# Two-layer transformer trunk with two attention branches and routed expert MLPs

A Trainium2 kernel in Tile, and a series of changes to it. Each change is traced through the code, then its result is given.

The kernel runs two layers over 512 tokens, held as four tiles of 128 rows: projections, two attention branches, a merge, routing to 32 experts, and a gated per-layer product. The weights of a `Stream` pass through hand-placed 8 KiB arena slots: a DMA writes the raw chunk, ScalarE copies it to a hi half in another slot, and the low half is written over the raw bytes, after which `mm3` multiplies in three matmuls. Routing builds ranks and places with matmuls in PSUM; the expert loop of 17 units gathers the rows of every unit but the first from `td`, multiplies each unit's rows by chunks from `we` and scatters results to `ybuf`. Pool tiles share slots by tag, and Tile places the waits that order the engines. Arena slots are reused in the order of the code, so a load into a slot has to stand after the last read of what the slot held.

## The inputs

The reference program's inputs, by name, type and shape:

~~~text
x: float32 [1, 512, 1024]
p: float32 [2, 1, 512, 256]
positions: int32 [1, 512]
g_mix: float32 [2, 1024]
w_in: float32 [2, 1024, 5120]
lam_q1: float32 [2, 64]
lam_k1: float32 [2, 64]
lam_q2: float32 [2, 64]
lam_k2: float32 [2, 64]
g_subln: float32 [2, 128]
w_br_a: float32 [2, 512, 1024]
w_br_b: float32 [2, 512, 1024]
w_o: float32 [2, 1024, 1024]
g_ffn: float32 [2, 1024]
w_router_group: float32 [2, 1024, 4]
b_router_group: float32 [2, 4]
w_router_expert: float32 [2, 1024, 32]
b_router_expert: float32 [2, 32]
w_exp_gate: float32 [2, 32, 1024, 256]
w_exp_up: float32 [2, 32, 1024, 256]
w_exp_down: float32 [2, 32, 256, 1024]
g_ple: float32 [2, 1024]
w_ple: float32 [2, 256, 1024]
w_ple_gate: float32 [2, 1024, 1024]
g_final: float32 [1024]
~~~

## The kernel

This version passes the check below. Parts that the changes do not touch are left out, as marked.

~~~python
import math
from contextlib import ExitStack
import numpy as np
import concourse.bass as bass
import concourse.tile as tile
from concourse import mybir
from concourse.bass import ds
from concourse._compat import with_exitstack
F32 = mybir.dt.float32
F32R = mybir.dt.float32r
BF = mybir.dt.bfloat16
I32 = mybir.dt.int32
AF = mybir.ActivationFunctionType
OP = mybir.AluOpType
AX = mybir.AxisListType
PSUM = bass.MemoryType.PSUM
DRAM = bass.MemoryType.DRAM
L = 2
S = 512
D = 1024
NT = S // 128
KT = D // 128
EPS = 1e-6
NG = 4
EG = 8
NE = NG * EG
HID = 256
CAP = 64
NP = NE // 2
BIG = 2048.0
NEG = -1e30
INV_FREQ = [1.0, 0.1939227432012558, 0.03760603070259094, 0.007292664609849453,
            0.0014142135623842478, 0.00027424818836152554, 5.3182957344688475e-05,
            1.0313385246263351e-05]
PAIRED = [(0, 0), (0, 1), (1, 0), (1, 1), (0, 2), (1, 2), (0, 3), (1, 3)]
PARTS = [(0, 2), (2, 1), (3, 1)]
EXPERT_SLOTS = [0, 1, 2, 3, 15, 16, 11, 12, 10, 6, 17, 18, 5, 4, 9, 7, 8, 20]
EARLY_FREE = {10, 5, 11, 12}
LAST_FREE = {10, 6, 4, 9, 5, 7, 8, 11, 12}
SPILL_AT = 8
# ... lines 41 to 49 left out
    def __init__(self, hi, lo):
        self.hi, self.lo = hi, lo
    def __getitem__(self, key):
        return Pair(self.hi[key], self.lo[key])
@with_exitstack
def trunk(ctx: ExitStack, tc: tile.TileContext, a, out):
    nc = tc.nc
    const = ctx.enter_context(tc.tile_pool(name="const", bufs=1))
    base = -(-nc.sbuf_base // 64) * 64
    nc.alloc_sbuf_tensor("arena", [128, 19 * 2048], F32, align_bytes=64)
    taken = [0]
    ps = ctx.enter_context(tc.tile_pool(name="ps", bufs=1, space=PSUM))
    dram = ctx.enter_context(tc.tile_pool(name="dram", bufs=1, space=DRAM))
    td = dram.tile([S, D], F32, name="td")
    xd = dram.tile([S, D], F32, name="xd")
    ybuf = dram.tile([2 * S, D], F32, name="ybuf")
    odd = [False]
    places = [None]
    def at(i, shape, dt, name):
        taken[0] += 1
        return nc.alloc_sbuf_tensor_at(f"{name}{taken[0]}", shape, dt, offset=base + int(i * 8192)).ap()
    def place(i):
        if odd[0] and i < 4:
            return i + 15
        return i - 15 if odd[0] and 14 < i < 19 else i
    def slot(i, shape, dt, name):
        if i == 20:
            return places[0].tile(shape, dt, name=name, tag="s20", bufs=1)
        return at(place(i), shape, dt, name)
    def p_proj():
        return ps.tile([128, 512], F32, name="proj", tag="proj", bufs=2)
    def p_z():
        return ps.tile([128, 512], F32, name="z", tag="z", bufs=4)
    def p_av():
        return ps.tile([128, 512], F32, name="av", tag="av", bufs=2)
    def mm3(o, lhs, rhs, start, stop, **kw):
        nc.tensor.matmul(o, lhs.hi, rhs.hi, start=start, stop=False, **kw)
        nc.tensor.matmul(o, lhs.hi, rhs.lo, start=False, stop=False, **kw)
        return nc.tensor.matmul(o, lhs.lo, rhs.hi, start=False, stop=stop, **kw)
    def mm(o, lhs, rhs, n):
        for k in range(n):
            mm3(o, lhs(k), rhs(k), k == 0, k == n - 1)
    def warm(n):
        p = p_z()
        for i in range(n):
            last = nc.tensor.matmul(p, onesb, onesb[:, None, :].to_broadcast([128, 4, 128]), start=True, stop=True)
        return last
    def f(ap):
        return ap.bitcast(F32)
    split_lo = [None]
    def split(src, dst, scale=None, eng=nc.vector):
        if scale is None:
            r = nc.scalar.activation(dst.hi, src, AF.Copy)
            split_lo[0] = eng.tensor_tensor(dst.lo, src, f(dst.hi), op=OP.subtract)
        else:
            r = nc.scalar.activation(dst.hi, src, AF.Copy, scale=scale)
            split_lo[0] = nc.vector.scalar_tensor_tensor(dst.lo, src, scale, f(dst.hi), op0=OP.mult, op1=OP.subtract)
        return r
# ... lines 108 to 115 left out
    temp = tmpc.enter_context(tc.tile_pool(name="temp", bufs=1, side="right"))
    ident = const.tile([128, 128], F32, name="ident")
# ... lines 118 to 120 left out
    identb = const.tile([128, 128], BF, name="identb")
    nc.vector.tensor_copy(identb, ident)
    scr = temp.tile([128, 128], F32, name="scr")
    nc.vector.memset(scr, -1.0)
    negones = const.tile([128, 128], F32R, name="negones")
    nc.vector.tensor_copy(negones, scr)
    scr2 = temp.tile([128, 128], F32, name="scr2")
    nc.gpsimd.affine_select(scr2, scr, pattern=[[-1, 128]], compare_op=OP.is_ge, fill=0.0,
                            base=0, channel_multiplier=1)
    negtri = const.tile([128, 128], F32R, name="negtri")
    nc.vector.tensor_copy(negtri, scr2)
    ones = temp.tile([128, 128], F32, name="ones")
    nc.vector.memset(ones, 1.0)
    onesb = const.tile([128, 128], BF, name="onesb")
    nc.vector.memset(onesb, 1.0)
    later = temp.tile([128, 128], F32, name="later")
    nc.gpsimd.affine_select(later, ones, pattern=[[1, 128]], compare_op=OP.is_gt, fill=0.0,
                            base=0, channel_multiplier=-1)
    laterb = const.tile([128, 128], BF, name="laterb")
    nc.vector.tensor_copy(laterb, later)
    maskb = const.tile([128, 128], BF, name="maskb")
    nc.vector.tensor_scalar(maskb, later, -1.0, -NEG, op0=OP.add, op1=OP.mult)
    qrow = const.tile([128, 128], BF, name="qrow")
    nc.vector.memset(qrow, 0.0)
    nc.vector.memset(qrow[0:1, :64], 1.0)
    krow = const.tile([128, 128], BF, name="krow")
    nc.vector.memset(krow, 0.0)
    nc.vector.memset(krow[0:1, 64:], NEG)
    zrow = const.tile([1, NT * (NG + NE)], BF, name="zrow")
    nc.vector.memset(zrow, 0.0)
    mhalf = const.tile([128, 1], F32, name="mhalf")
    nc.vector.memset(mhalf, -0.5)
    epsc = const.tile([128, 1], F32, name="epsc")
    nc.vector.memset(epsc, EPS)
    iota32 = const.tile([128, NE], F32, name="iota32")
    nc.gpsimd.iota(iota32, pattern=[[1, NE]], base=0, channel_multiplier=0,
                   allow_small_or_imprecise_dtypes=True)
    iotas = const.tile([128, CAP + 1], F32, name="iotarow")
# ... lines 159 to 161 left out
    tokm = const.tile([128, 2, NT], F32, name="tokm")
    nc.gpsimd.iota(tokm, pattern=[[S, 2], [128, NT]], base=-int(BIG), channel_multiplier=1,
                   allow_small_or_imprecise_dtypes=True)
    sub = const.tile([128, L], F32, name="sub")
    rw = const.tile([128, KT, NG + NE], F32, name="rw")
    rb = const.tile([128, L, NG + NE], F32, name="rb")
    gb = const.tile([128, D], F32, name="gb")
    gcol = const.tile([128, 2, KT], F32, name="gcol")
    rs = const.tile([128, NT], F32, name="rs")
    cos = const.tile([128, NT, 8], F32, name="cos")
    sin = const.tile([128, NT, 8], F32, name="sin")
    def rotary(temp, after):
        posi = temp.tile([128, NT], I32, name="posi")
        nc.sync.dma_start(posi, a["pos"])
        with tc.issue_after(after.ins):
            angles(temp, posi)
    def angles(temp, posi):
        pos = temp.tile([128, NT], F32, name="pos")
        nc.vector.tensor_copy(pos, posi)
        ang = temp.tile([128, NT, 8], F32, name="ang")
        kk = temp.tile([128, NT, 8], F32, name="kk")
# ... lines 183 to 201 left out
    neglam = const.tile([128, L], F32, name="neglam")
    def lambdas():
        nc.sync.dma_start(rb, a["rb"])
        nc.sync.dma_start(sub, a["subln"])
        wide = npool.tile([128, D], F32, name="wide", tag="xs", bufs=2)
# ... lines 207 to 212 left out
        lsum = npool.tile([128, L, 2], F32, name="lsum")
# ... lines 214 to 221 left out
    npool = ctx.enter_context(tc.tile_pool(name="norm", bufs=1))
    normed = [None]
    def norm(src, gain):
        pool = npool
        ss = pool.tile([128, 1], F32, name="ss", tag="ss", bufs=4)
        xs = pool.tile([128, D], F32, name="xs", tag="xs", bufs=2)
        nc.scalar.activation(xs, src, AF.Square, accum_out=ss)
        r = pool.tile([128, 1], F32, name="r", tag="r", bufs=4)
# ... lines 230 to 232 left out
        return xs
    def transposed(xs):
        for h in range(2):
            p = p_z()
# ... lines 237 to 240 left out
    class Halves:
        def __init__(self, s, name):
            self.t = [Pair(slot(s[h], [128, 4, 512], F32R, f"{name}h{h}"),
                           slot(s[2 + h], [128, 4, 512], F32R, f"{name}l{h}")) for h in range(2)]
        def __call__(self, k, n0=0, n1=512):
            return self.t[k // 4][:, k % 4, n0:n1]
    def turn_in(xs, hT, t):
        for h, p in transposed(xs):
            split(p, hT.t[h][:, :, t * 128:(t + 1) * 128])
    class Stream:
        def __init__(self, srcs, raws, his=(7, 8), pieces=1, first=(), eng=nc.vector, pool=(), depth=None, quick=()):
            self.pool, self.pooled = pool, None
            self.eng = eng
# ... lines 254 to 258 left out
            self.nsplit = 0
        def load(self, i, eng=nc.sync, parts=1):
            if i < len(self.srcs) and i not in self.raw:
                src, shape = self.srcs[i][:2]
                s = self.raws[i % len(self.raws)]
                self.raw[i] = slot(s, list(shape), F32, "raw")
                self.low[i] = None if s == 20 else slot(s, list(shape), F32R, "wlo")
                for c in range(parts):
                    n = shape[1] // parts
                    self.loaded = eng.dma_start(self.raw[i][:, c * n:(c + 1) * n], src[:, c * n:(c + 1) * n])
        def apart(self, r, lows, low):
# ... lines 270 to 272 left out
            lows.append(low)
        def split(self, i, part=None, one=None):
            if part == "lo":
                w, raw = self.done[i], self.raw[i]
                n = raw.shape[1] // self.pieces
                lows = []
                for c in range(self.pieces):
                    c = slice(c * n, (c + 1) * n)
                    if one is None:
                        r = nc.gpsimd.tensor_tensor(w.lo[:, c], raw[:, c], f(w.hi[:, c]), op=OP.subtract)
                    else:
                        r = nc.vector.scalar_tensor_tensor(w.lo[:, c], raw[:, c], one, f(w.hi[:, c]),
                                                           op0=OP.mult, op1=OP.subtract)
                    self.apart(r, lows, r)
            elif i < len(self.srcs) and i not in self.done:
                self.load(i)
                shape = list(self.srcs[i][1])
                j = self.nsplit % len(self.his)
                self.nsplit += 1
                hi = self.first[i] if i < len(self.first) else self.his[j]
                w = Pair(slot(hi, shape, F32R, "whi"), self.low[i])
                n = max(1, shape[1] // (4 if i < len(self.first) else self.pieces))
                lows = []
                for c in range(shape[1] // n):
                    eng = nc.gpsimd if (i % 3, c) in self.pool else nc.vector if (i, c) in self.quick else self.eng
                    c = slice(c * n, (c + 1) * n)
                    if part == "hi":
                        nc.scalar.activation(w.hi[:, c], self.raw[i][:, c], AF.Copy)
                    elif len(self.srcs[i]) > 2:
                        self.hi = split(self.raw[i][:, c], w[:, c], self.srcs[i][2][:, c])
                        self.apart(self.hi, lows, split_lo[0])
                    else:
                        self.hi = split(self.raw[i][:, c], w[:, c], eng=nc.vector if i < len(self.first) else eng)
                        self.lo = split_lo[0]
                        self.apart(self.hi, lows, self.lo)
                self.done[i] = w
        def get(self, ahead=1):
            self.i += 1
            for j in range(ahead + 1):
                self.split(self.i - 1 + j)
            return self.done[self.i - 1]
        def ahead(self, less=0, split=False):
            if split:
                for j in range(len(self.his) - less):
                    self.split(self.i + j)
            for i in range(self.i, min(self.i + self.depth, len(self.srcs))):
                s = [self.raws[j % len(self.raws)] for j in range(i + 1)]
                if s[-1] in s[self.i - less:-1]:
                    break
                self.load(i)
    streams = [Stream([(a["win"][l, c], (128, KT, 256)) for c in range(20)]
                      + [(a["wo"][l, c], (128, KT, 256)) for c in range(4)], (5, 4, 9), pieces=2, first=(17, 15), eng=nc.gpsimd, quick=((8,0),(8,1),(9,0)))
               for l in range(L)]
    for l in range(L):
        std = (128, KT, 256)
        odd[0] = l % 2 == 1
        ws1 = streams[l]
        ws2 = Stream([(a["wple"][l], (128, 2, D))] + [(a["wpg"][l, c], std, gcol[:, 1]) for c in range(4)], (10, 6, 4, 9), his=(7, 8), pieces=8, first=(5,))
        if l == 0:
            hT = Halves([0, 1, 2, 3], "hT")
            first = ExitStack()
            warm(14)
            wk = first.enter_context(tc.tile_pool(name="first", bufs=1))
            xt = [wk.tile([128, D], F32, name=f"xt{t}") for t in range(NT)]
            for t in range(NT):
                nc.sync.dma_start(xt[t], a["x"][t * 128:(t + 1) * 128, :])
                if t == 0:
                    nc.sync.dma_start(gb, a["gains"][0])
                if t < 2:
                    ws1.load(t, parts=2 - t)
            for t in range(NT):
                turn_in(norm(xt[t], gb), hT, t)
            first.close()
        work = ctx.enter_context(ExitStack())
        wk = work.enter_context(tc.tile_pool(name=f"att{l}", bufs=1))
        split_at = [None]
        ws_n = [0]
        def next_ws(dt=F32R):
            ws_n[0] += 1
            return at(10 + ws_n[0] % 2 / 2, [128, 2, 512], dt, "ws")
        def values(s, stacked=False):
            if stacked:
                v = [slot(s + i, [128, 2, 8, 128], F32R, "v") for i in range(2)]
            else:
                v = Pair(slot(s, [128, NT, 512], F32R, "vhi"), slot(s + 1, [128, NT, 512], F32R, "vlo"))
            ws = [ws1.get(), ws1.get(0)]
            for c, t in PAIRED:
                w = ws[c]
                p = (p_av if c else p_proj)()[:, :256]
                mm(p, lambda k: hT(k, t * 128, (t + 1) * 128), lambda k: w[:, k], KT)
                if stacked:
                    o = v[t // 2][:, t % 2, 4 * c:4 * c + 4]
                    split_at[0] = split(p.rearrange("p (h d) -> p h d", h=4), Pair(o[:, :, :64], o[:, :, 64:]))
                else:
                    split_at[0] = split(p, v[:, t, c * 256:(c + 1) * 256])
# ... lines 368 to 371 left out
            def __init__(self, i, kl):
                u = slot(17 + i % 2, [128, 4, 512], F32R, "qk")
                self.q, self.k, self.kl = (u[:, 0], u[:, 1]), (u[:, 2], u[:, 3]), kl
# ... lines 375 to 403 left out
        def sb_head(qk, v, yT, pair, b):
            r, o64 = slice(64 * b, 64 * b + 64), slice(64 - 64 * b, 128 - 64 * b)
            off = {3: 0, 2: 256, 1: 512, 0: 896}
            spb = wk.tile([128, 2, 1408], F32R, name="spb", tag="seq", bufs=2)
            nc.gpsimd.memset(f(spb[:, :, 0:128]), 0.0)
            av = p_av()
            for kb in range(NT - 1, -1, -1):
# ... lines 411 to 417 left out
                lt = wk.tile([128, 512], F32, name="lt", tag="lt", bufs=2)[:, :n - pad]
# ... lines 419 to 433 left out
                w = wk.tile([128, 512], F32, name="w", tag="w", bufs=2)[:, :n - pad]
# ... lines 435 to 444 left out
            ty = npool.tile([128, 2, 512], F32, name="ty", tag="xs", bufs=2)
# ... lines 446 to 454 left out
        for pair in range(4):
            for b in range(2):
                sb_head(unit, v, yaT, pair, b)
            if pair < 3:
                unit = sb_qk(pair + 1)
        def da_tokens(tm, w, ts):
            for t in ts:
                p = p_proj()[:, :256]
                mm(p, lambda k: hT(k, t * 128, (t + 1) * 128), lambda k: w[:, k], KT)
                nc.scalar.activation(tm[:, t], p.rearrange("p (g d) -> p g d", g=4), AF.Copy)
        def da_rope(tm, t0, t1):
# ... lines 466 to 469 left out
            ro = wk.tile([128, 4, 2, 4, 8], F32, name="ro", tag="ro", bufs=1)[:, :, :n]
# ... lines 471 to 484 left out
        def da_new():
            return wk.tile([128, NT, 4, 64], F32, name="tm", tag="tm", bufs=1)
        def da_scores(qk, j):
            n = 128 * (j + 1)
            zs = []
            mx = wk.tile([128, 2], F32, name="mx", tag="mx", bufs=4)
            sm = wk.tile([128, 2], F32, name="sm", tag="sm", bufs=4)
# ... lines 492 to 501 left out
            rc = wk.tile([128, 2], F32, name="rc", tag="rc", bufs=4)
# ... lines 503 to 517 left out
        def da_av(av, v, ap, h, j):
            for kb in range(j + 1):
                mm3(av[:, (j - 1) * 128:(j + 1) * 128], v[:, kb, h * 128:(h + 1) * 128],
                    Pair(ap[:, 0, kb], ap[:, 1, kb]), kb == 0 and j == 1, kb == j, skip_group_check=True)
        def da_out(av, yT, h):
            sq = wk.tile([128, 512], F32, name="sq", tag="w", bufs=2)
            nc.scalar.activation(sq, av, AF.Square)
            sqs = wk.tile([128, 2, 512], F32R, name="sqs", tag="seq", bufs=2)
# ... lines 526 to 541 left out
        for h in range(4):
# ... lines 543 to 547 left out
            aps = [wk.tile([128, 2, 4, 256], F32R, name="ap", tag="seq", bufs=2) for i in range(2)]
# ... lines 549 to 568 left out
        wl = low.enter_context(tc.tile_pool(name=f"low{l}", bufs=1, side="right"))
        work = ctx.enter_context(ExitStack())
        wk = work.enter_context(tc.tile_pool(name=f"mrg{l}", bufs=1))
        mT = [Pair(slot(17 + h, [128, 4, 512], F32R, f"mh{h}"),
                   wl.tile([128, 4, 512], F32R, name=f"ml{h}")) for h in range(2)]
        x = None
        for dt in range(KT):
            w = ws1.get()
            sg = npool.tile([128, 2, 512], F32, name="sg", tag="xs", bufs=2)
# ... lines 578 to 583 left out
            for j, (yT, nm) in enumerate(((yaT, "bra"), (ybT, "brb"))):
                raw = wk.tile([128, 4, 128], F32, name="brw", tag="brw", bufs=3)
                nc.sync.dma_start(raw, a[nm][l, dt])
                br = Pair(wk.tile([128, 4, 128], F32R, name="brh", tag="brh", bufs=2),
                          wk.tile([128, 4, 128], F32R, name="brl", tag="brl", bufs=2))
# ... lines 589 to 604 left out
        keep = work.enter_context(tc.tile_pool(name=f"moe{l}", bufs=1))
        routing = ctx.enter_context(ExitStack())
        wk = routing.enter_context(tc.tile_pool(name=f"route{l}", bufs=1))
        def wt(name, shape, dt=F32):
            return (keep if name in ("idx", "dst", "gm2", "cint", "fo", "rt", "gate", "cnts", "spl", "spi", "one64") else wk).tile(shape, dt, name=name)
# ... lines 610 to 621 left out
        pr = ps.tile([128, 512], F32, name="rank", tag="av", bufs=2)
        rk = pr[:, :(NT + 1) * NE].rearrange("p (t e) -> p t e", e=NE)
        pi = ps.tile([128, 512], F32, name="places", tag="av", bufs=2)[:, :NP]
        scratch = {}
        def again(name, shape):
            if name not in scratch:
                scratch[name] = wk.tile([128, 2] + shape[2:], F32, name=name)
            return scratch[name][:, :shape[1]]
# ... lines 630 to 641 left out
        def route(t0, t1):
            ts = slice(t0, t1)
            n = t1 - t0
            wide = [128, n, NG, EG]
            el = lg[:, ts, NG:].rearrange("p t (g e) -> p t g e", g=NG)
            oh = [again(f"oh{i}", wide) for i in range(2)]
            first_max(el, top[:, 0, ts], oh[0], t0, t1, NG, EG, "ra")
            first_max(lg[:, ts, None, :NG], gmx[:, ts, None], goh[:, ts, None], t0, t1, 1, NG, "rg")
            e2 = again("rest", wide)
            flat = "p t g e -> p t (g e)"
            nc.vector.scalar_tensor_tensor(e2.rearrange(flat), oh[0].rearrange(flat), NEG, lg[:, ts, NG:],
                                           op0=OP.mult, op1=OP.add)
            first_max(e2, top[:, 1, ts], oh[1], t0, t1, NG, EG, "rb")
            gb4 = goh[:, ts, :, None].to_broadcast(wide)
            for i in range(2):
                nc.vector.tensor_tensor(fo[:, i, ts].rearrange("p t (g e) -> p t g e", g=NG), oh[i], gb4, op=OP.mult)
            nc.vector.tensor_tensor(fob[:, ts], fo[:, 0, ts], fo[:, 1, ts], op=OP.add)
            for t in range(t0, t1):
                for tt in range(t + 1):
                    nc.tensor.matmul(rk[:, t], laterb if tt == t else onesb, fob[:, tt], start=tt == 0, stop=tt == t,
                                     skip_group_check=True)
            nc.vector.scalar_tensor_tensor(own[:, ts], rk[:, ts, ::NP], 1.0, fob[:, ts, ::NP], op0=OP.add, op1=OP.mult)
            for t in range(t0, t1):
                for b in range(2):
                    nc.vector.tensor_scalar(sel[:, t, b], iotanext, own[:, t, b:b + 1], rs[:, t:t + 1],
                                            op0=OP.is_equal, op1=OP.mult)
            nc.vector.tensor_tensor(tok[:, :, ts], fo[:, :, ts],
                                    tokm[:, :, ts, None].to_broadcast([128, 2, n, NE]), op=OP.mult)
            nc.vector.tensor_tensor(tmp[:, :, ts], fo[:, :, ts], rk[:, None, ts].to_broadcast([128, 2, n, NE]), op=OP.mult)
            nc.vector.tensor_reduce(rt[:, :, ts], tmp[:, :, ts], axis=AX.X, op=OP.add)
            nc.vector.tensor_tensor(oc[:, :, ts], iotarow[:, None, None, :].to_broadcast([128, 2, n, CAP]),
                                    rt[:, :, ts, None].to_broadcast([128, 2, n, CAP]), op=OP.is_equal)
            for t in range(t0, t1):
                for i in range(2):
                    for b in range(2):
                        last_place[0] = nc.tensor.matmul(pi[b * CAP:(b + 1) * CAP], oc[:, i, t],
                                                         tok[:, i, t, b * NP:(b + 1) * NP], start=i + t == 0,
                                                         stop=i == 1 and t == NT - 1, tile_position=(0, b * CAP),
                                                         skip_group_check=True)
# ... lines 681 to 683 left out
        ssq = wk.tile([128, NT, 3], F32, name="ssq")
        xs, spare = {}, None
        def part(t, i, cols=None):
            c0, n = cols or PARTS[i]
            xc = x[:, t][:, c0 * 256:(c0 + n) * 256]
            junk = wk.tile([128, 512], F32, name="junk", tag="junk", bufs=1)[:, :n * 256]
            nc.scalar.activation(junk, xc, AF.Square, accum_out=ssq[:, t, i:i + 1])
            first = 0 if spare else 1
            if i == first:
                xs[t] = (spare or npool).tile([128, D], F32, name="xs", tag="xs", bufs=4 if spare else 2)
# ... lines 694 to 696 left out
        def rstd(t):
            ss = wk.tile([128, 1], F32, name="ss", tag="ss", bufs=2)
# ... lines 699 to 703 left out
        def turned(t, i):
# ... lines 705 to 709 left out
            tT = wk.tile([128, 512], F32, name="tT", tag="tT", bufs=3)[:, :n * 256]
            nc.vector.tensor_copy(tT, pt)
            return t, i, tT
        def logits(t, i, tT):
# ... lines 714 to 717 left out
            return r
        def picked(t):
            for k in range(KT):
                nc.tensor.matmul(g0[k // 4][:, k % 4 * 128:(k % 4 + 1) * 128], x[:, t][:, k * 128:(k + 1) * 128],
                                 sel[:, t], start=False, stop=t == NT - 1 and k % 4 == 3, skip_group_check=True)
        untold, unsummed = [], []
        for half in range(2):
            ws = [ws1.get(), ws1.get(0)]
            for cc, t in PAIRED if half else [(c, t) for c in range(2) for t in range(NT)]:
                w, c = ws[cc], 2 * half + cc
                p = p_proj()[:, :256]
                mm(p, lambda k: mT[k // 4][:, k % 4, t * 128:(t + 1) * 128], lambda k: w[:, k], KT)
                if t == NT - 1 and not half:
                    ws1.ahead(1 - cc, cc == 0)
                xc = x[:, t][:, c * 256:(c + 1) * 256]
                nc.vector.tensor_tensor(xc, xc, p, op=OP.add)
# ... lines 734 to 748 left out
                r = rstd(t)
                last_act = nc.scalar.activation(xs[t], xs[t], AF.Copy, scale=r)
                nc.vector.scalar_tensor_tensor(lg[:, t], plog[:, t], r, rb[:, l], op0=OP.mult, op1=OP.add)
                last_td = nc.scalar.dma_start(td[t * 128:(t + 1) * 128, :], xs[t])
                if t == NT - 1:
                    with tc.issue_after(last_logits.ins):
                        g0 = [p_proj() for h in range(2)]
                        for p in g0:
                            nc.tensor.matmul(p, zrow[:, :128], zrow[:, None, :128].to_broadcast([1, 4, 128]),
                                             start=True, stop=False, skip_group_check=True)
                        for tt in range(t):
                            picked(tt)
                if t:
                    route(0 if t == 1 else t, t + 1)
                if t == NT - 1:
                    picked(t)
        low.close()
        xgs = work.enter_context(tc.tile_pool(name=f"rows{l}", bufs=1, side="right"))
        places[0] = xgs
        ring = [gb] + [npool.tile([128, D], F32, name="ring", tag="xs", bufs=2) for i in range(2)]
        units = list(range(SPILL_AT)) + [None] + list(range(SPILL_AT, NP))
        turns = [0]
        def row_place():
            turns[0] += 1
            return ring[(turns[0] - 1) % 4]
        def rows(dst, place, gone):
            pf = keep.tile(list(place.shape), F32, name="pf")
            nc.vector.tensor_scalar(pf, place, BIG, 0.0, op0=OP.add, op1=OP.max)
            nc.vector.tensor_copy(dst, pf)
            ge = keep.tile(list(place.shape), F32, name="ge")
            nc.vector.tensor_scalar(ge, pf, float(S), -float(S), op0=OP.is_ge, op1=OP.mult)
            nc.vector.tensor_tensor(gone, pf, ge, op=OP.add)
        idx = wt("idx", [128, NP], I32)
        dst = wt("dst", [128, NP], I32)
        rows(dst, pi, idx)
        with tc.issue_after(last_place[0].ins):
            for t in range(NT):
                nc.tensor.matmul(rk[:, NT], onesb, fob[:, t], start=t == 0, stop=t == NT - 1)
        with tc.issue_after(last_place[0].ins):
            warm(16)
        cnts = wt("cnts", [128, NE])
        nc.vector.tensor_copy(cnts, rk[:, NT])
        many = wt("many", [128, 2, NE])
        cm = wt("cm", [128, 2])
# ... lines 793 to 806 left out
        def fetch(e):
            g = row_place()
            gi = nc.gpsimd.indirect_dma_start(
                out=g[:len_of(e)], out_offset=None, in_=td,
                in_offset=bass.IndirectOffsetOnAxis(ap=where_of(e, idx), axis=0), bounds_check=S - 1, oob_is_err=False)
            return g, gi
        sidx = [None, None]
        def len_of(e):
            return CAP if e is None else 128
        def where_of(e, ix):
            return (sidx[ix is dst][:, 0:1]) if e is None else ix[:, e:e + 1]
        curT = xgs.tile([128, 2, 4, 128], F32, name="gT0", tag="dhi", bufs=1)
        curT = [curT[:, h] for h in range(2)]
        nc.vector.tensor_tensor(curT[0], g0[0].rearrange("p (k n) -> p k n", k=4),
                                gcol[:, 0, :4, None].to_broadcast([128, 4, 128]), op=OP.mult)
        for k in range(4):
            nc.scalar.activation(curT[1][:, k], g0[1][:, k * 128:(k + 1) * 128], AF.Copy, scale=gcol[:, 0, 4 + k:5 + k])
# ... lines 824 to 841 left out
        def flat(src):
            return src.rearrange("o p k n -> (o p) k n")
        spill = [None]
        def sides(u):
            return [(None, 0)] if u is None else [(u, 0), (u + NP, CAP)]
# ... lines 847 to 850 left out
        class Chunks:
            def __init__(self):
# ... lines 853 to 859 left out
                self.tiles = []
            def load(self, eng=nc.sync):
                e, part = self.order[self.n]
                w = slot(self.slots[self.n], [128, 2, D] if part == 2 else [128, 4, 512], F32, "raw")
                self.loaded = eng.dma_start(w, chunk(e, part))
                self.tiles.append(w)
                self.n += 1
            def ahead(self, most=999):
                while self.n < min(most, len(self.order)) and self.slots[self.n] not in self.slots[self.i:self.n]:
                    if self.order[self.n][0] is None and spill[0] is None:
                        break
                    self.load()
            def get(self):
                self.i += 1
                return self.tiles[self.i - 1]
        we = Chunks()
        we.ahead(EXPERT_SLOTS.index(20))
        def spilled(pool):
            pl = pool.tile([128, 2 * NT, NE], F32, name="pl")
            nc.vector.tensor_tensor(pl, fo.rearrange("p i t n -> p (i t) n"),
                                    spl[:, None, :].to_broadcast([128, 2 * NT, NE]), op=OP.mult)
            sp = pool.tile([128, 2, NT], F32, name="sp")
            nc.vector.tensor_reduce(sp.rearrange("p i t -> p (i t)"), pl, axis=AX.X, op=OP.add)
            nc.vector.scalar_tensor_tensor(sp, rt, 2.0 * CAP, sp, op0=OP.is_lt, op1=OP.mult)
            bad = pool.tile([128, 2, NT], F32, name="bad")
            nc.vector.tensor_scalar(bad, rt, float(CAP), None, op0=OP.is_ge)
            nc.vector.tensor_tensor(sp, sp, bad, op=OP.mult)
            nc.vector.tensor_tensor(bad, bad, sp, op=OP.subtract)
            return sp, bad
        def after():
            sp, bad = spilled(keep)
            nc.vector.tensor_scalar(bad, bad, -1.0, 1.0, op0=OP.mult, op1=OP.add)
            nc.vector.tensor_tensor(gm2, gate, bad, op=OP.mult)
            nc.vector.scalar_tensor_tensor(sp, rt, -float(CAP - 1), sp, op0=OP.add, op1=OP.mult)
            nc.vector.tensor_scalar(sp, sp, -1.0, None, op0=OP.add)
            os = keep.tile([128, 2, NT, CAP], F32, name="os")
# ... lines 896 to 901 left out
            for i in range(2):
                sidx[i] = keep.tile([CAP, 1], I32, name=f"sidx{i}")
            rows(sidx[1], p, sidx[0])
        gm2 = wt("gm2", [128, 2, NT])
        routing.close()
        def act(wk, p, n, bufs=2):
            sg = wk.tile([128, HID], F32, name="sgm", tag="sgm", bufs=bufs)[:n]
            sigmoid(sg, p[:, :HID])
            nc.vector.tensor_tensor(sg, sg, p[:, :HID], op=OP.mult)
            nc.vector.tensor_tensor(sg, sg, p[:, HID:], op=OP.mult)
            return sg
        rv = nc.values_load(cint[0:1, 0:1], min_val=0, max_val=4 * NE)
        with tc.If(rv > 1), tc.tile_pool(name=f"over{l}", bufs=1) as wk:
            _, govr = spilled(wk)
            nc.vector.tensor_tensor(govr, govr, gate, op=OP.mult)
            nc.vector.memset(ring[1], 0.0)
            for t in range(2 * NT):
                nc.sync.dma_start(ybuf[t * 128:(t + 1) * 128, :], ring[1])
            ovg = wk.tile([128, NT, NE], F32, name="ovg")
            ov2 = wk.tile([128, NT, NE], F32, name="ov2")
            for i, o in enumerate((ovg, ov2)):
                nc.vector.tensor_tensor(o, fo[:, i], govr[:, i, :, None].to_broadcast([128, NT, NE]), op=OP.mult)
            nc.vector.tensor_tensor(ovg, ovg, ov2, op=OP.add)
            cnt = wk.tile([128, 1], F32, name="cnt")
            nc.vector.memset(cnt, 0.0)
            with tc.For_i(0, NE, 1) as ev:
                wa = wk.tile([128, 4, 512], F32, name="fwa")
                nc.sync.dma_start(wa, a["wgu"][l, ds(ev, 1), 0].rearrange("o p k n -> (o p) k n"))
                wb = slot(20, [128, 4, 512], F32, "fwb")
                nc.sync.dma_start(wb, a["wgu"][l, ds(ev, 1), 1].rearrange("o p k n -> (o p) k n"))
                oh = wk.tile([128, NE], F32, name="foh")
                nc.vector.tensor_scalar(oh, iota32, cnt, None, op0=OP.is_equal)
                nc.vector.tensor_scalar(cnt, cnt, 1.0, None, op0=OP.add)
                for t in range(NT):
                    tl = ring[1]
                    nc.sync.dma_start(tl, td[t * 128:(t + 1) * 128, :])
                    tT = ring[2].rearrange("p (k n) -> p k n", k=KT)
                    for h, p in transposed(tl):
                        nc.vector.tensor_copy(tT[:, 4 * h:4 * h + 4], p)
                    col = wk.tile([128, NE], F32, name="col")
                    nc.vector.tensor_tensor(col, ovg[:, t], oh, op=OP.mult)
                    cs = wk.tile([128, 1], F32, name="cs")
                    nc.vector.tensor_reduce(cs, col, axis=AX.X, op=OP.add)
                    p = p_proj()
                    for k in range(KT):
                        nc.tensor.matmul(p, tT[:, k], (wa, wb)[k // 4][:, k % 4], start=k == 0, stop=k == KT - 1)
                    sg = act(wk, p, 128, bufs=1)
                    pt = p_z()
                    hid = wk.tile([128, 2, 128], F32, name="fhid")
                    for c in range(2):
                        nc.tensor.transpose(pt[:, c * 128:(c + 1) * 128], sg[:, c * 128:(c + 1) * 128], ident)
                    nc.scalar.activation(hid, pt[:, :256].rearrange("p (c n) -> p c n", c=2), AF.Copy)
                    for h in range(2):
                        wd = wk.tile([128, 2, 512], F32, name="fwd", tag="fwd", bufs=1)
                        nc.sync.dma_start(wd, a["wdn"][l, ds(ev, 1)].rearrange("o p k n -> (o p) k n")[:, :, h * 512:(h + 1) * 512])
                        py = p_av()
                        for c in range(2):
                            nc.tensor.matmul(py, hid[:, c], wd[:, c], start=c == 0, stop=c == 1)
                        xc = x[:, t][:, h * 512:(h + 1) * 512]
                        nc.vector.scalar_tensor_tensor(xc, py, cs, xc, op0=OP.mult, op1=OP.add)
        work2 = ctx.enter_context(ExitStack())
        wk = work2.enter_context(tc.tile_pool(name=f"exp{l}", bufs=1))
        ring.append(wk.tile([128, D], F32, name="ring"))
        def turn(g, n):
            gT = []
            for h in range(2):
                gT.append(wk.tile([128, 4, 128], F32, name="gT", tag="gT", bufs=4)[:, :, :n])
                p = p_av()
                for k in range(4):
                    nc.tensor.transpose(p[:, k * n:(k + 1) * n], g[:n, (4 * h + k) * 128:(4 * h + k + 1) * 128],
                                        ident[:n, :n])
                src = p[:, :4 * n].rearrange("p (k n) -> p k n", k=4)
                if h:
                    nc.vector.tensor_copy(gT[h], src)
                else:
                    nc.scalar.activation(gT[h], src, AF.Copy)
            return gT
        def up(u, gT):
            p = p_proj()[:len_of(u), :]
            for h in range(2):
                ws = [we.get() for _ in sides(u)]
                for k in range(4):
                    for (_, r), w in zip(sides(u), ws):
                        nc.tensor.matmul(p[r:r + CAP], gT[h][:, k, r:r + CAP], w[:, k], start=h + k == 0, stop=h + k == 4,
                                         tile_position=(0, r), skip_group_check=True)
                we.ahead()
            return act(wk, p, len_of(u))
        def finish(u, sg):
            n = len_of(u)
            ws = [we.get() for _ in sides(u)]
            pt = p_z()
            for c in range(2):
                nc.tensor.transpose(pt[:, c * n:(c + 1) * n], sg[:, c * 128:(c + 1) * 128], ident[:n, :n])
            hid = wk.tile([128, 2, 128], F32, name="hid", tag="hid", bufs=2)[:, :, :n]
            nc.scalar.activation(hid, pt[:, :2 * n].rearrange("p (c n) -> p c n", c=2), AF.Copy)
            y = row_place()[:n]
            for h in range(2):
                py = p_z()[:n, :]
                for c in range(2):
                    for (_, r), w in zip(sides(u), ws):
                        nc.tensor.matmul(py[r:r + CAP], hid[:, c, r:r + CAP], w[:, c, h * 512:(h + 1) * 512], start=c == 0,
                                         stop=c == 1, tile_position=(0, r), skip_group_check=True)
                if h:
                    nc.vector.tensor_copy(y[:, 512:], py)
                else:
                    nc.scalar.activation(y[:, :512], py, AF.Copy)
            we.ahead()
            return nc.gpsimd.indirect_dma_start(
                out=ybuf, out_offset=bass.IndirectOffsetOnAxis(ap=where_of(u, dst), axis=0), in_=y, in_offset=None,
                bounds_check=2 * S - 1, oob_is_err=False)
        pp = [None, None]
        def ple_rows():
            for t in range(NT):
                p = p_z()
                for k in range(2):
                    nc.tensor.transpose(p[:, k * 128:(k + 1) * 128], praw[:, t, k * 128:(k + 1) * 128], ident)
                split(p[:, :256].rearrange("p (k n) -> p k n", k=2), pT[:, :, t * 128:(t + 1) * 128])
            ws2.get(0)
        def ple_product(t):
            wp = ws2.done[0]
            if t % 2 == 0:
                pp[t // 2] = slot(11 + t // 2, [128, 2, D], F32, f"pp{t // 2}")
            for h in range(2):
                p = p_proj()
                mm(p, lambda k: pT[:, k, t * 128:(t + 1) * 128], lambda k: wp[:, k, h * 512:(h + 1) * 512], 2)
                nc.scalar.activation(pp[t // 2][:, t % 2, h * 512:(h + 1) * 512], p, AF.Copy)
        after()
        spill[0] = nc.values_load(spi[0:1, 0:1], engines=(mybir.EngineType.SP,), min_val=0, max_val=NE - 1)
        last = None
        for i, u in enumerate(units):
            if i + 2 < len(units):
                gs.append(fetch(units[i + 2]))
            if i + 1 < len(units):
                nxtT = turn(gs[i + 1][0], len_of(units[i + 1]))
            if i == len(units) - 5:
                praw = row_place().rearrange("p (t n) -> p t n", t=NT)
                nc.sync.dma_start(praw, a["p"][l])
                pT = xgs.tile([128, 2, 2, 512], F32R, name="pT", tag="dhi", bufs=1)
                pT = Pair(pT[:, 0], pT[:, 1])
                ws2.load(0)
            if i == len(units) - 4:
                ple_rows()
            sg = up(u, curT)
            if last:
                finish(*last)
            last, curT = (u, sg), nxtT
            if i >= len(units) - 4:
                ple_product(i - len(units) + 4)
            if we.n == len(we.order):
                for c in range(1, 4):
                    ws2.load(c)
        ws2.load(4)
        finish(*last)
        ws2.split(1)
        ws2.split(2)
        work2.close()
        gT = Halves([15, 16, 17, 18], "gT")
        for t in range(NT):
            ygs = slot(t, [128, 2, D], F32, "yg")
            got = nc.sync.dma_start(ygs, ybuf.rearrange("(i t p) d -> t p i d", i=2, p=128)[t])
            for i in range(2):
                nc.vector.scalar_tensor_tensor(x[:, t], ygs[:, i], gm2[:, i, t:t + 1], x[:, t], op0=OP.mult, op1=OP.add)
            ss = npool.tile([128, 1], F32, name="ss", tag="ss", bufs=4)
            nc.scalar.activation(ygs[:, 0], x[:, t], AF.Square, accum_out=ss)
            r = rs[:, t:t + 1]
            nc.scalar.activation(r, ss, AF.Ln, scale=1.0 / D, bias=epsc[:, 0:1])
            nc.scalar.activation(r, r, AF.Exp, scale=-0.5)
            turn_in(x[:, t], gT, t)
        nc.sync.dma_start(gb, a["gains"][3 * l + 3])
        if l + 1 < L:
            odd[0] = not odd[0]
            streams[l + 1].load(0, nc.gpsimd)
            odd[0] = not odd[0]
        work2.close()
        work.close()
        work = ctx.enter_context(ExitStack())
        wk = work.enter_context(tc.tile_pool(name=f"ple{l}", bufs=1))
        ssq = wk.tile([128, NT, 3], F32, name="ssq2")
        nc.vector.memset(ssq, 0.0)
        xs, spare = {}, wk
        for half in range(2):
            ws = [ws2.get(), ws2.get(0)]
            if half:
                if l + 1 < L:
                    odd[0] = not odd[0]
                    for i in range(2):
                        streams[l + 1].split(i)
                    odd[0] = not odd[0]
            banks = {}
            for cc, t in PAIRED:
                w, c = ws[cc], 2 * half + cc
                wide = not half or t < NT - 1
                if cc == 0 or not wide:
                    banks[t] = (p_av if (t + (cc and not wide)) % 2 else p_proj)()
                mm(banks[t][:, cc * 256:(cc + 1) * 256], lambda k: gT(k, t * 128, (t + 1) * 128), lambda k: w[:, k], KT)
                if t == NT - 1 and not half:
                    ws2.ahead(1 - cc, cc == 0)
                    if cc and l + 1 < L:
                        odd[0] = not odd[0]
                        streams[l + 1].load(1, nc.gpsimd)
                        odd[0] = not odd[0]
                if wide and cc == 0:
# ... lines 1104 to 1107 left out
                with tc.high_priority() if not wide else ExitStack():
                    s = wk.tile([128, 512], F32, name="ps", tag="ps", bufs=3)[:, :n]
# ... lines 1110 to 1112 left out
                    z = wk.tile([128, 512], F32, name="pz", tag="pz", bufs=3)[:, :n]
# ... lines 1114 to 1138 left out
    def __init__(self, halves):
        self.h = halves
    def __getitem__(self, key):
        t = key[1]
        return self.h[t // 2][:, t % 2]
def _layout(i):
    c = np.ascontiguousarray
    def cols(w, n):
        l, k, m = w.shape
        return w.reshape(l, k // 128, 128, m // n, n).transpose(0, 3, 2, 1, 4)
# ... lines 1149 to 1151 left out
    def inter(p, q, n):
        l, k, m = p.shape
        return np.stack([p.reshape(l, k, m // n, n), q.reshape(l, k, m // n, n)], 3).reshape(l, k, 2 * m)
# ... lines 1155 to 1183 left out
def kernel(**inputs):
# ... lines 1185 to 1189 left out
    for name, v in arrays.items():
        feed[f"in_{name}_dram"] = v
        aps[name] = nc.dram_tensor(f"in_{name}_dram", v.shape, mybir.dt.from_np(v.dtype), kind="ExternalInput").ap()
    out = nc.dram_tensor("out_0_dram", (S, D), F32, kind="ExternalOutput").ap()
# ... lines 1194 to 1198 left out
~~~

## The check

Each version is built for the chip and then run in the instruction-level simulator with its race detector on. The run must end, and the outputs must be finite and agree with the reference within bounds. A version can fail by a data race (a PSUM bank conflict among them), a semaphore race, a deadlock, NaN or inf, wrong values, a read of memory that it has not written, or a refusal by the build. The simulator fills memory that was never written with NaN and refuses most reads of bytes that still belong to an earlier tile. Tile gives a tile its slot at its first write; tiles of one tag take their slots in the order in which the code first writes them, while other ready work may be reordered; a deadlock over slots is found when the kernel is built.

## Change 1, to the kernel above

~~~diff
--- before.py
+++ after.py
@@ -327,7 +327,7 @@
         std = (128, KT, 256)
         odd[0] = l % 2 == 1
         ws1 = streams[l]
-        ws2 = Stream([(a["wple"][l], (128, 2, D))] + [(a["wpg"][l, c], std, gcol[:, 1]) for c in range(4)], (10, 6, 4, 9), his=(7, 8), pieces=8, first=(5,))
+        ws2 = Stream([(a["wple"][l], (128, 2, D))] + [(a["wpg"][l, c], std, gcol[:, 1]) for c in range(4)], (10, 6, 4, 9), his=(7, 8, 5), pieces=8, first=(5,))
         if l == 0:
             hT = Halves([0, 1, 2, 3], "hT")
             first = ExitStack()
@@ -929,6 +929,8 @@
                 nc.sync.dma_start(wa, a["wgu"][l, ds(ev, 1), 0].rearrange("o p k n -> (o p) k n"))
                 wb = slot(20, [128, 4, 512], F32, "fwb")
                 nc.sync.dma_start(wb, a["wgu"][l, ds(ev, 1), 1].rearrange("o p k n -> (o p) k n"))
+                wd = xgs.tile([128, 2, D], F32, name="fwd", tag="dhi", bufs=1)
+                nc.sync.dma_start(wd, a["wdn"][l, ds(ev, 1)].rearrange("o p k n -> (o p) k n"))
                 oh = wk.tile([128, NE], F32, name="foh")
                 nc.vector.tensor_scalar(oh, iota32, cnt, None, op0=OP.is_equal)
                 nc.vector.tensor_scalar(cnt, cnt, 1.0, None, op0=OP.add)
~~~

The change adds slot 5 to the `his` of `ws2`, and has each pass of the overflow loop load a whole `wdn` expert into a `wd` tile of `xgs` tag `dhi`, while the inner `wd` loads stay. Two things are to be checked: whether the `dhi` slot can pass from `curT` to `wd` at that point, and whether slot 5 keeps each hi half until its last matmul.

`curT` is an `xgs` tile with `tag="dhi", bufs=1`, so the tag has one slot. It takes that slot at its first write, before the overflow branch. Its readers are the 16 matmuls of `up(u, curT)` at `i == 0`, which the code writes after the branch, and the slot is released only after them.

`wd` is first written inside `with tc.If(rv > 1)`, and the branch is scheduled as one unit, so the whole branch waits for the slot. `up` cannot overtake it: its `p_proj()` tile follows the branch's `p = p_proj()` in tag `proj`, and tiles of one tag are first written in code order. The branch waits for `curT`, and `curT` waits for matmuls behind the branch. The circle is closed with one slot.

For slot 5, `split(2)` now takes `his[2 % 3]`, which is 5. In layer 0, `streams[l + 1].load(0, nc.gpsimd)` writes `raws[0]`, also 5, before the first gate half reads that hi half. This second fault needs a run to appear, while the slot circle already stops the build.

Verdict: it deadlocks.

Result: the version deadlocked.

~~~text
DeadlockException: Deadlock detected!
Tile fwd_4922 (needed by I-4876, BassTileConditionalBlock from kernel.py::914) is waiting for a slot of tag 'dhi' of pool 'rows0' (bufs=1); all of that tag's slots are held by gT0_4800.
If the tiles on a line above must be live at the same time, raise bufs= for their tag or give some of them another tag.
  line 1196, in kernel: with tile.TileContext(nc) as tc:
~~~

## Change 2, to the kernel above

~~~diff
--- before.py
+++ after.py
@@ -327,7 +327,7 @@
         std = (128, KT, 256)
         odd[0] = l % 2 == 1
         ws1 = streams[l]
-        ws2 = Stream([(a["wple"][l], (128, 2, D))] + [(a["wpg"][l, c], std, gcol[:, 1]) for c in range(4)], (10, 6, 4, 9), his=(7, 8), pieces=8, first=(5,))
+        ws2 = Stream([(a["wple"][l], (128, 2, D))] + [(a["wpg"][l, c], std, gcol[:, 1]) for c in range(4)], (10, 6, 4, 9), his=(7, 8, 5), pieces=8, first=(5,))
         if l == 0:
             hT = Halves([0, 1, 2, 3], "hT")
             first = ExitStack()
~~~

The change adds slot 5 as a third entry in the `his` of `ws2`, so the hi halves of the gate chunks rotate over three slots. Two things are to be checked: whether slot 5 belongs to one hi half alone from its split until its last matmul, and whether the extra split in `ws2.ahead` writes only slots whose earlier contents have been read.

`ws2` numbers `wple` as source 0 and the gate chunks 1 to 4. `split(0)` takes slot 5 from `first`, `split(1)` takes `his[1 % 3]`, slot 8, and `split(2)` takes `his[2 % 3]`, slot 5. The `wple` half there is finished, because `ple_product(3)` stands earlier. Chunk 2 then needs slot 5 through the `cc == 1` matmuls of the first half.

After the `turn_in` loop and before that half, layer 0 runs `streams[l + 1].load(0, nc.gpsimd)`. Its `raws` are `(5, 4, 9)`, `place` leaves 5 unchanged, and the chunk's 8 × 256 floats fill all 8192 bytes. The `mm` at pair `(1, 0)` therefore reads a hi half whose bytes now belong to the next layer's raw chunk. A chip would multiply by the wrong weights.

The extra split is clean. `ws2.ahead(1, True)` splits chunks 3 and 4 into slots 7 and 8. Slot 7's expert chunks were all read by the end of `finish(*last)`, and slot 8's chunk 1 was read by the `mm` just before. Slot 5 alone breaks the version.

Verdict: it reads memory that it has not written, or goes out of bounds.

Result: the version read memory that it had not written, or went out of bounds.

~~~text
RuntimeError: Attempt to read data for sbuf tensor whi253_6487 (id: 713) accessed memory that's potentially conflicting with
  - raw262_6598 (line 70, id: 726)
~~~

## Change 3, to the kernel above

~~~diff
--- before.py
+++ after.py
@@ -327,7 +327,7 @@
         std = (128, KT, 256)
         odd[0] = l % 2 == 1
         ws1 = streams[l]
-        ws2 = Stream([(a["wple"][l], (128, 2, D))] + [(a["wpg"][l, c], std, gcol[:, 1]) for c in range(4)], (10, 6, 4, 9), his=(7, 8), pieces=8, first=(5,))
+        ws2 = Stream([(a["wple"][l], (128, 2, D))] + [(a["wpg"][l, c], std, gcol[:, 1]) for c in range(4)], (10, 6, 4, 9), his=(7, 8, 5), pieces=8, first=(5,))
         if l == 0:
             hT = Halves([0, 1, 2, 3], "hT")
             first = ExitStack()
@@ -929,6 +929,8 @@
                 nc.sync.dma_start(wa, a["wgu"][l, ds(ev, 1), 0].rearrange("o p k n -> (o p) k n"))
                 wb = slot(20, [128, 4, 512], F32, "fwb")
                 nc.sync.dma_start(wb, a["wgu"][l, ds(ev, 1), 1].rearrange("o p k n -> (o p) k n"))
+                wd = xgs.tile([128, 2, D], F32, name="fwd", tag="dhi", bufs=1)
+                nc.sync.dma_start(wd, a["wdn"][l, ds(ev, 1)].rearrange("o p k n -> (o p) k n"))
                 oh = wk.tile([128, NE], F32, name="foh")
                 nc.vector.tensor_scalar(oh, iota32, cnt, None, op0=OP.is_equal)
                 nc.vector.tensor_scalar(cnt, cnt, 1.0, None, op0=OP.add)
@@ -1033,13 +1035,13 @@
                 gs.append(fetch(units[i + 2]))
             if i + 1 < len(units):
                 nxtT = turn(gs[i + 1][0], len_of(units[i + 1]))
-            if i == len(units) - 5:
+            if i == len(units) - 6:
                 praw = row_place().rearrange("p (t n) -> p t n", t=NT)
                 nc.sync.dma_start(praw, a["p"][l])
                 pT = xgs.tile([128, 2, 2, 512], F32R, name="pT", tag="dhi", bufs=1)
                 pT = Pair(pT[:, 0], pT[:, 1])
                 ws2.load(0)
-            if i == len(units) - 4:
+            if i == len(units) - 5:
                 ple_rows()
             sg = up(u, curT)
             if last:
@@ -1048,9 +1050,8 @@
             if i >= len(units) - 4:
                 ple_product(i - len(units) + 4)
             if we.n == len(we.order):
-                for c in range(1, 4):
+                for c in range(1, 5):
                     ws2.load(c)
-        ws2.load(4)
         finish(*last)
         ws2.split(1)
         ws2.split(2)
~~~

The change adds slot 5 to the `his` of `ws2`, loads a `wd` tile of tag `dhi` in the overflow loop, and moves the `praw` block, `ple_rows` and `ws2.load(4)` earlier. Two things are to be checked: whether the `dhi` slot can pass from `curT` to `wd` inside the loop, and whether slot 10 holds the low half of `wple` through the last `ple_product`.

Tag `dhi` of `xgs` has `bufs=1`. `curT` fills that slot from `g0` before the overflow branch, and its readers are the matmuls of `up(u, curT)` in iteration 0, after the branch. `wd` has its first write inside `tc.For_i` within `tc.If(rv > 1)`, and the `If` is scheduled whole, so the branch cannot start without the slot. `up` writes a `proj` tile that the code places after the branch's own `p_proj()`, and first writes of one tag keep code order, so `up` stays behind the branch. The holder's release needs `up`, `up` needs the branch, and the branch needs the slot. The build finds this deadlock.

`ws2.load(4)` writes `raws[4 % 4]`, slot 10, where `split(0)` left the low half of `wple` over its raw bytes. Its new guard, `we.n == len(we.order)`, counts only expert loads and does not wait for `ple_product(3)` in the last iteration, so the low half loses its ordering.

Slot 5 is a further fault: `split(2)` uses it, and `streams[l + 1].load(0, nc.gpsimd)` overwrites it before the gate matmuls. Both need a run, which the build never reaches.

Verdict: it deadlocks.

Result: the version deadlocked.

~~~text
DeadlockException: Deadlock detected!
Tile fwd_4922 (needed by I-4876, BassTileConditionalBlock from kernel.py::914) is waiting for a slot of tag 'dhi' of pool 'rows0' (bufs=1); all of that tag's slots are held by gT0_4800.
If the tiles on a line above must be live at the same time, raise bufs= for their tag or give some of them another tag.
  line 1195, in kernel: with tile.TileContext(nc) as tc:
~~~

## Change 4, to the kernel above

~~~diff
--- before.py
+++ after.py
@@ -327,7 +327,7 @@
         std = (128, KT, 256)
         odd[0] = l % 2 == 1
         ws1 = streams[l]
-        ws2 = Stream([(a["wple"][l], (128, 2, D))] + [(a["wpg"][l, c], std, gcol[:, 1]) for c in range(4)], (10, 6, 4, 9), his=(7, 8), pieces=8, first=(5,))
+        ws2 = Stream([(a["wple"][l], (128, 2, D))] + [(a["wpg"][l, c], std, gcol[:, 1]) for c in range(4)], (10, 6, 4, 9), his=(7, 8, 5), pieces=8, first=(5,))
         if l == 0:
             hT = Halves([0, 1, 2, 3], "hT")
             first = ExitStack()
@@ -929,6 +929,8 @@
                 nc.sync.dma_start(wa, a["wgu"][l, ds(ev, 1), 0].rearrange("o p k n -> (o p) k n"))
                 wb = slot(20, [128, 4, 512], F32, "fwb")
                 nc.sync.dma_start(wb, a["wgu"][l, ds(ev, 1), 1].rearrange("o p k n -> (o p) k n"))
+                wd = xgs.tile([128, 2, D], F32, name="fwd", tag="dhi", bufs=1)
+                nc.sync.dma_start(wd, a["wdn"][l, ds(ev, 1)].rearrange("o p k n -> (o p) k n"))
                 oh = wk.tile([128, NE], F32, name="foh")
                 nc.vector.tensor_scalar(oh, iota32, cnt, None, op0=OP.is_equal)
                 nc.vector.tensor_scalar(cnt, cnt, 1.0, None, op0=OP.add)
@@ -952,11 +954,9 @@
                         nc.tensor.transpose(pt[:, c * 128:(c + 1) * 128], sg[:, c * 128:(c + 1) * 128], ident)
                     nc.scalar.activation(hid, pt[:, :256].rearrange("p (c n) -> p c n", c=2), AF.Copy)
                     for h in range(2):
-                        wd = wk.tile([128, 2, 512], F32, name="fwd", tag="fwd", bufs=1)
-                        nc.sync.dma_start(wd, a["wdn"][l, ds(ev, 1)].rearrange("o p k n -> (o p) k n")[:, :, h * 512:(h + 1) * 512])
                         py = p_av()
                         for c in range(2):
-                            nc.tensor.matmul(py, hid[:, c], wd[:, c], start=c == 0, stop=c == 1)
+                            nc.tensor.matmul(py, hid[:, c], wd[:, c, h * 512:(h + 1) * 512], start=c == 0, stop=c == 1)
                         xc = x[:, t][:, h * 512:(h + 1) * 512]
                         nc.vector.scalar_tensor_tensor(xc, py, cs, xc, op0=OP.mult, op1=OP.add)
         work2 = ctx.enter_context(ExitStack())
@@ -1048,9 +1048,8 @@
             if i >= len(units) - 4:
                 ple_product(i - len(units) + 4)
             if we.n == len(we.order):
-                for c in range(1, 4):
+                for c in range(1, 5):
                     ws2.load(c)
-        ws2.load(4)
         finish(*last)
         ws2.split(1)
         ws2.split(2)
~~~

The change adds slot 5 to the `his` of `ws2`, replaces the overflow loop's half loads of `wdn` by one `wd` tile of tag `dhi`, and moves `ws2.load(4)` into the unit loop. Two things are to be checked: whether slots 5 and 10 keep their weights until the last matmul that reads them, and whether the `dhi` slot is free of `curT` when `wd` is written.

With `his=(7, 8, 5)`, `split(2)` takes `his[2 % 3]`, slot 5, and its matmuls come in the first gate half. `streams[l + 1].load(0, nc.gpsimd)` stands before that half in layer 0 and writes `raws[0]`, slot 5, so this hi half is lost. Slot 10 holds the low half of `wple`. `ws2.load(4)` writes there once `we.n == len(we.order)`, a test that does not ask whether `ple_product(3)` has run. Both matter only in a run.

`wd` takes tag `dhi`, `bufs=1`, inside `tc.If(rv > 1)`. The single slot belongs to `curT`, written before the branch and read by `up(u, curT)` at `i == 0` after it. The branch is one scheduling unit and waits for the slot. `up` waits for the branch, because its `p_proj()` tile comes after the branch's `p_proj()` and first writes of tag `proj` keep code order. `curT` is released only after `up`. Each of the three waits for another, and using the whole `wd` in `py` changes none of it. The build stops here, before either weight slot is read.

Verdict: it deadlocks.

Result: the version deadlocked.

~~~text
DeadlockException: Deadlock detected!
Tile fwd_4922 (needed by I-4876, BassTileConditionalBlock from kernel.py::914) is waiting for a slot of tag 'dhi' of pool 'rows0' (bufs=1); all of that tag's slots are held by gT0_4800.
If the tiles on a line above must be live at the same time, raise bufs= for their tag or give some of them another tag.
  line 1193, in kernel: with tile.TileContext(nc) as tc:
~~~

## Change 5, to the kernel above

~~~diff
--- before.py
+++ after.py
@@ -1033,41 +1033,48 @@
                 gs.append(fetch(units[i + 2]))
             if i + 1 < len(units):
                 nxtT = turn(gs[i + 1][0], len_of(units[i + 1]))
-            if i == len(units) - 5:
+            if i == len(units) - 1:
                 praw = row_place().rearrange("p (t n) -> p t n", t=NT)
                 nc.sync.dma_start(praw, a["p"][l])
-                pT = xgs.tile([128, 2, 2, 512], F32R, name="pT", tag="dhi", bufs=1)
-                pT = Pair(pT[:, 0], pT[:, 1])
-                ws2.load(0)
-            if i == len(units) - 4:
-                ple_rows()
             sg = up(u, curT)
             if last:
                 finish(*last)
             last, curT = (u, sg), nxtT
-            if i >= len(units) - 4:
-                ple_product(i - len(units) + 4)
-            if we.n == len(we.order):
-                for c in range(1, 4):
-                    ws2.load(c)
-        ws2.load(4)
         finish(*last)
+        for i in range(4):
+            ws2.load(i)
+        work2.close()
+        pT = xgs.tile([128, 2, 2, 512], F32R, name="pT", tag="dhi", bufs=1)
+        pT = Pair(pT[:, 0], pT[:, 1])
+        for t in range(NT):
+            p = p_z()
+            for k in range(2):
+                nc.tensor.transpose(p[:, k * 128:(k + 1) * 128], praw[:, t, k * 128:(k + 1) * 128], ident)
+            ts = slice(t * 128, (t + 1) * 128)
+            split(p[:, :256].rearrange("p (k n) -> p k n", k=2), pT[:, :, ts])
+        wp = ws2.get(0)
         ws2.split(1)
-        ws2.split(2)
-        work2.close()
+        pp = [slot(11 + h, [128, 2, D], F32, f"pp{h}") for h in range(2)]
+        for t in range(NT):
+            for h in range(2):
+                p = p_proj()
+                mm(p, lambda k: pT[:, k, t * 128:(t + 1) * 128], lambda k: wp[:, k, h * 512:(h + 1) * 512], 2)
+                nc.scalar.activation(pp[t // 2][:, t % 2, h * 512:(h + 1) * 512], p, AF.Copy)
+        ws2.ahead(0, True)
+        nc.sync.dma_start(gb, a["gains"][3 * l + 3])
         gT = Halves([15, 16, 17, 18], "gT")
         for t in range(NT):
             ygs = slot(t, [128, 2, D], F32, "yg")
             got = nc.sync.dma_start(ygs, ybuf.rearrange("(i t p) d -> t p i d", i=2, p=128)[t])
             for i in range(2):
                 nc.vector.scalar_tensor_tensor(x[:, t], ygs[:, i], gm2[:, i, t:t + 1], x[:, t], op0=OP.mult, op1=OP.add)
+            xs = npool.tile([128, D], F32, name="xs", tag="xs", bufs=2)
             ss = npool.tile([128, 1], F32, name="ss", tag="ss", bufs=4)
-            nc.scalar.activation(ygs[:, 0], x[:, t], AF.Square, accum_out=ss)
+            nc.scalar.activation(xs, x[:, t], AF.Square, accum_out=ss)
             r = rs[:, t:t + 1]
             nc.scalar.activation(r, ss, AF.Ln, scale=1.0 / D, bias=epsc[:, 0:1])
             nc.scalar.activation(r, r, AF.Exp, scale=-0.5)
             turn_in(x[:, t], gT, t)
-        nc.sync.dma_start(gb, a["gains"][3 * l + 3])
         if l + 1 < L:
             odd[0] = not odd[0]
             streams[l + 1].load(0, nc.gpsimd)
~~~

The change moves the `ws2` loads behind the unit loop and the `p` transposes and `wple` products behind `work2.close()`, loads `praw` in the last iteration, and writes the squares to a new `xs` tile. Two things are to be checked: whether the `xs` tiles can take their slots from the `ring` tiles, and whether the row behind `praw` stays allocated until its transposes have read it.

`ring` holds `gb`, two `npool` tiles of tag `xs` with `bufs=2`, and one tile of `exp{l}`. The two `npool` rows fill tag `xs`. They are used by the overflow branch, `fetch`, `turn` and `finish`, all placed before the new `xs = npool.tile(...)`, and none of those needs a new `xs` tile. The rows are therefore released, and the first two `xs` tiles take their slots. The next two follow, since an `xs` tile has one accessor, the `AF.Square` activation.

`praw` takes its row in iteration 16 of 17. No fetch follows, since `i + 2` is 18, so only that iteration's `finish` and `finish(*last)` call `row_place` again. Two calls do not bring round a ring of four. Should the row be the `exp{l}` tile, its release still depends on every accessor, the transposes included. No pool opens between `work2.close()` and them; the next is `ple{l}`.

Every expert chunk has been read by the end of `finish(*last)`, before `ws2.load(0)` to `ws2.load(3)`. Slot 10 gets chunk 4 only after the `wple` products, so their low half is intact.

Verdict: it passes the check.

Result: the version passed the check.
